# A change to a kernel

A Trainium2 kernel in raw Bass. Each change is traced through the code before it is run; then its result is given, and at the end why.

## The inputs

From the reference program:

~~~python
D_MODEL = 1024
BATCH = 1
SEQ = 1024
DEPTH = 1
HEAD_DIM = 64
ROPE_THETA = 10000.0
NORM_EPS = 1e-6
NEG_INF = -1e30
BIG = 1e4
NSA_HEADS = 8
NSA_KV_HEADS = 2
NSA_GROUP = NSA_HEADS // NSA_KV_HEADS
CMP_BLOCK = 32
CMP_STRIDE = 16
CMP_HIDDEN = 256
SLC_BLOCK = 64
SLC_TOPN = 8
SLC_LOCAL = 2
WINDOW = 512
NSA_QCHUNK = 64
DSA_HEADS = 8
IDX_HEADS = 4
IDX_DIM = 64
DSA_TOPK_MAX = 256
DSA_QCHUNK = 128
D_FF = -(-8 * D_MODEL // (3 * 256)) * 256
IN_SPLIT = (
    NSA_HEADS * HEAD_DIM,
    NSA_KV_HEADS * HEAD_DIM,
    NSA_KV_HEADS * HEAD_DIM,
    NSA_KV_HEADS * HEAD_DIM,
    NSA_KV_HEADS * HEAD_DIM,
    NSA_KV_HEADS * HEAD_DIM,
    NSA_KV_HEADS * HEAD_DIM,
    3 * NSA_HEADS,
    DSA_HEADS * HEAD_DIM,
    HEAD_DIM,
    HEAD_DIM,
    IDX_HEADS * IDX_DIM,
    IDX_DIM,
    IDX_HEADS,
    2 * D_MODEL,
)
D_IN = sum(IN_SPLIT)
kernel_name = 'hybrid_nsa_dsa_gated_block'
_drawn_inputs = setup_inputs
def setup_inputs(seed: int = 0) -> dict:
    key = jax.random.key(seed)
    ks = jax.random.split(key, 17)
    f32 = jnp.float32
    def w(k, shape, fan_in):
        return jax.random.normal(k, shape, f32) * fan_in ** -0.5
    def gain(k, shape):
        return 1.0 + 0.05 * jax.random.normal(k, shape, f32)
    return {
        'x': jax.random.normal(ks[0], (BATCH, SEQ, D_MODEL), f32),
        'norm_mix': gain(ks[1], (DEPTH, D_MODEL)),
        'w_in': w(ks[2], (DEPTH, D_MODEL, D_IN), D_MODEL),
        'cmp_pos_k': 0.1 * jax.random.normal(ks[3], (DEPTH, CMP_BLOCK, HEAD_DIM), f32),
        'cmp_w1_k': w(ks[4], (DEPTH, CMP_BLOCK * HEAD_DIM, CMP_HIDDEN), CMP_BLOCK * HEAD_DIM),
        'cmp_w2_k': w(ks[5], (DEPTH, CMP_HIDDEN, HEAD_DIM), CMP_HIDDEN),
        'cmp_pos_v': 0.1 * jax.random.normal(ks[6], (DEPTH, CMP_BLOCK, HEAD_DIM), f32),
        'cmp_w1_v': w(ks[7], (DEPTH, CMP_BLOCK * HEAD_DIM, CMP_HIDDEN), CMP_BLOCK * HEAD_DIM),
        'cmp_w2_v': w(ks[8], (DEPTH, CMP_HIDDEN, HEAD_DIM), CMP_HIDDEN),
        'w_branch_nsa': w(ks[9], (DEPTH, NSA_HEADS * HEAD_DIM, D_MODEL), NSA_HEADS * HEAD_DIM),
        'w_branch_dsa': w(ks[10], (DEPTH, DSA_HEADS * HEAD_DIM, D_MODEL), DSA_HEADS * HEAD_DIM),
        'w_out': w(ks[11], (DEPTH, D_MODEL, D_MODEL), D_MODEL),
        'norm_ffn': gain(ks[12], (DEPTH, D_MODEL)),
        'w_gate': w(ks[13], (DEPTH, D_MODEL, D_FF), D_MODEL),
        'w_up': w(ks[14], (DEPTH, D_MODEL, D_FF), D_MODEL),
        'w_down': w(ks[15], (DEPTH, D_FF, D_MODEL), D_FF),
        'norm_final': gain(ks[16], (D_MODEL,)),
    }
def setup_inputs(seed=0):
    import zlib
    import numpy as np
    out = dict(_drawn_inputs(seed))
    spreads = {}
    factors = {'norm_mix': 3.323, 'cmp_pos_k': 8.0, 'cmp_pos_v': 3.856, 'norm_ffn': 3.703}
    for name, (base, spread) in spreads.items():
        noise = np.random.default_rng([zlib.crc32(name.encode()), seed]).standard_normal(out[name].shape)
        drawn = base * np.exp(spread * noise) if base else spread * noise
        out[name] = __import__('jax').numpy.asarray(drawn.astype(out[name].dtype))
    for name, factor in factors.items():
        out[name] = (out[name] * factor).astype(out[name].dtype)
    return out
~~~

## The kernel

This version passes the check below. Parts that the changes do not touch are left out, as marked.

~~~python
from contextlib import ExitStack
import numpy as np
from concourse import mybir
F32 = mybir.dt.float32
F32R = mybir.dt.float32r
BF16 = mybir.dt.bfloat16
I32 = mybir.dt.int32
ALU = mybir.AluOpType
ACT = mybir.ActivationFunctionType
X = mybir.AxisListType.X
P = 128
HD = 64
NEG = -1e30
# ... lines 14 to 17 left out
def hybrid_block(nc, A, out, scratch):
    _, S, D = A["x"].shape
# ... lines 20 to 22 left out
    H, KV, G = 8, 2, 4
# ... lines 24 to 26 left out
    SLC, NSLC, TOPN = 64, S // 64, 8
# ... lines 28 to 46 left out
    def sb(stack, name, shape, dt=F32):
        return stack.enter_context(nc.sbuf_tensor(name, shape, dt))
# ... lines 49 to 65 left out
    v_slc = sb(mix, "v_slc", [P, NT, KV * HD])
    with ExitStack() as s:
        xsq = sb(s, "x_squares", [P, D])
    v_win = sb(mix, "v_win", [P, NT, KV * HD])
# ... lines 70 to 82 left out
    slcb = sb(mix, "slc_bias", [P, KV, S])
# ... lines 84 to 86 left out
    xTh = sb(one, "xTh", [P, KT, S], F32R)
    xTl = sb(one, "xTl", [P, KT, S], F32R)
    RAW, RING = 2, 4
    def ring_memory(stack, tag):
        raw = [sb(stack, f"{tag}_raw{n}", [P, 1024]) for n in range(RAW)]
        pairs = [[sb(stack, f"{tag}_{part}{n}", [P, 1024], F32R) for part in ("hi", "lo")] for n in range(RING)]
        return raw, [hi for hi, _ in pairs], [lo for _, lo in pairs]
    raw1, hi1, lo1 = ring_memory(one, "w1")
    zs = [sb(one, f"z{n}", [P, 512]) for n in range(2)]
    rot = sb(one, "rotated", [P, 512])
    ro = [sb(one, f"roped{n}", [P, 512]) for n in range(2)]
    blk = [sb(one, f"blocks{n}", [P, 8, P], F32R) for n in range(3)]
    kcvc = [sb(one, f"kcvc{n}", [P, 2 * P]) for n in range(3)]
    cosT = sb(one, "cosT", [P, NT, HD])
    sinT = sb(one, "sinT", [P, NT, HD])
    with ExitStack() as s:
        iqT = sb(s, "iqT", [P, IH, S], F32R)
        ikT = sb(s, "ikT", [P, 2, S], F32R)
    with ExitStack() as s:
        tq = [sb(s, f"turned{n}", [P, 8, P], F32R) for n in range(2)]
        gst = [sb(s, f"gate_out{n}", [P, 512]) for n in range(2)]
        tk_gt = sb(s, "above", [P, S])
        tk_eq = sb(s, "equal", [P, S])
        tk_cum = sb(s, "equal_so_far", [P, S])
    one.close()
    att = ExitStack()
    with ExitStack() as s:
        w2c = [sb(s, f"cmp_w2_{n}", [P, HH, 2, HD]) for n in "kv"]
        posc = [sb(s, f"cmp_pos_{n}", [P, CBLK]) for n in "kv"]
        xc = [sb(s, f"cmp_x_{n}", [P, JP, KV, 64]) for n in "kv"]
        hid_k = sb(s, "cmp_hid_k", [P, HH, KV * 64])
        hid_v = sb(s, "cmp_hid_v", [P, HH, KV, 2, 64])
    yTh, yTl, y_raw = {}, {}, {}
    for set_ in ("nsa", "dsa"):
        yTh[set_, 0] = sb(att, f"yTh0_{set_}", [P, KT // 2, HALF], F32R)
        yTl[set_, 0] = sb(att, f"yTl0_{set_}", [P, KT // 2, HALF], F32R)
        with ExitStack() as s:
            y_raw[set_] = sb(s, f"y_raw_{set_}", [P, KT // 2, HALF])
        yTl[set_, 1] = sb(att, f"yTl1_{set_}", [P, KT // 2, HALF], F32R)
    PT = 8
    with ExitStack() as s:
        pT = [sb(s, f"pT{n}", [P, 512]) for n in range(PT)]
    for set_ in ("nsa", "dsa"):
        yTh[set_, 1] = sb(att, f"yTh1_{set_}", [P, KT // 2, HALF], F32R)
    with ExitStack() as s:
        w1c = [sb(s, f"cmp_w1_{n}", [P, JP, HH * P]) for n in "kv"]
    kT = {a: sb(att, f"kT_{a}", [P, KV, 2, S], F32R) for a in ("win", "slc")}
    work = ExitStack()
    SR = 6
    s_sb = [sb(work, f"s{n}", [P, S]) for n in range(SR)]
# ... lines 137 to 143 stand in the diff
    r_wide = sb(work, "row_factors_wide", [P, H, HD])
    c_st = sb(work, "c_st", [P, 4, H])
    pg = sb(work, "p_group", [P, KV, 68])
    bs = sb(work, "blk_score", [P, KV, NSLC])
    rk = sb(work, "rank", [P, KV, NSLC])
# ... lines 149 to 155 stand in the diff
    sb(work, "skip_merged", [P, HALF + 2 * HALF])
# ... lines 157 to 163 stand in the diff
    NF = FT // 2
    late = ExitStack()
    raw2, hi2, lo2 = ring_memory(late, "w2")
    with ExitStack() as s:
        p1_odd = sb(s, "p1_odd", [P, 2, HALF])
        u2 = sb(s, "u2", [P, 2, HALF])
        u3 = sb(s, "u3", [P, 2, HALF])
        cg = {b: sb(s, f"gate_{b}", [P, HALF]) for b in ("22", "21")}
        a11_odd = sb(s, "a11_odd", [P, HALF])
        cg["12"] = sb(s, "gate_12", [P, HALF])
        cu = {b: sb(s, f"act_{b}", [P, HALF]) for b in ("22", "21", "12")}
        asum = {n: sb(s, f"act_sum{n}", [P, HALF]) for n in (1, 2, 4)}
    hrow = sb(late, "h", [P, NT, D])
    with ExitStack() as s:
        q1 = sb(s, "wd_11", [P, NF, HALF])
    bh = sb(late, "bh", [P, KT, HALF], F32R)
    bl = sb(late, "bl", [P, KT, HALF], F32R)
    with ExitStack() as s:
        act_raw = [sb(s, f"act_raw{n}", [P, HALF]) for n in range(6)]
    a1_odd = sb(late, "a1_odd", [P, 1024])
    a2_odd = sb(late, "a2_odd", [P, 1024])
    a21 = sb(late, "a21", [P, 1024])
    a22 = sb(late, "a22", [P, 1024])
    a11_even = sb(late, "a11_even", [P, HALF])
    p1_even = sb(late, "p1_even", [P, 2, HALF])
    with ExitStack() as s:
        ma = sb(s, "ma", [P, HALF])
        mb = sb(s, "mb", [P, HALF])
    ws = {n: sb(late, f"w_sum{n}", [P, 1024]) for n in (1, 2, 3)}
    with ExitStack() as s:
        gain2 = sb(s, "gain2", [P, D])
    with ExitStack() as s:
        u11_first = [sb(s, f"up_11_{n}", [P, HALF]) for n in range(2)]
    ws[4] = sb(late, "w_sum4", [P, 1024])
    with ExitStack() as s:
        mTh = sb(s, "mTh", [P, KT, S], F32R)
        mTl = sb(s, "mTl", [P, KT, S], F32R)
        squares = sb(s, "squares", [P, D])
        mf = [sb(s, f"merged{n}", [P, HALF]) for n in range(2)]
        gl = [sb(s, f"gates{n}", [P, 2, HALF]) for n in range(2)]
        xl = [gl[n][:, 0, :] for n in range(2)]
    with ExitStack() as s:
        q2 = sb(s, "wd_12", [P, NF, HALF])
        sb(s, "skip_wd", [P, HALF])
        q3 = sb(s, "wd_22", [P, NF, HALF])
    th, tl = {}, {}
    for b in ("T2", "T3", "T1", "T4", "B22"):
        th[b] = sb(late, f"{b}_hi", [P, KT // 2, HALF], F32R)
        tl[b] = sb(late, f"{b}_lo", [P, KT // 2, HALF], F32R)
    late.close()
# ... lines 214 to 462 left out
    bs_done, rank_done = sem("blk_score_done"), sem("rank_done")
    dve_seq, pool_seq = sem("dve_seq"), sem("pool_seq")
# ... lines 465 to 486 left out
    tt_ps, th_done, tl_done = sem("tt_ps"), sem("th"), sem("tl")
    a1_in, a2_in = [sem(f"a1_in{n}") for n in range(2)], [sem(f"a2_in{n}") for n in range(2)]
    a21_in, a22_in = sem("a21_in"), sem("a22_in")
    ws_done, wh_done, wl_done = sem("w_sums"), sem("wh"), sem("wl")
    f_ps, p1_done, s11_done, c11_done = sem("f_ps"), sem("p1_copied"), sem("silu_11"), sem("act_11")
    g11_done, u11_done, v_done = sem("gate_11"), sem("up_11"), sem("u2_and_p5")
    u2_done, u3_done = sem("u2"), sem("u3")
    c22_done, c21_done, c12_done = sem("c22"), sem("c21"), sem("c12")
    silu_done, prod_done, as_done = sem("silu"), sem("act"), sem("act_sums")
    st11 = [sem(f"stored_a11_{n}") for n in range(2)]
    st = {p_: sem(f"stored_p{p_}") for p_ in (2, 3, 4, 5, 6, 7)}
    ar_in = [sem(f"act_in{n}") for n in range(6)]
    q1_in, q2_in, q3_in = [sem(f"wd1_in{n}") for n in range(len(wd_pieces))], sem("wd2_in"), sem("wd3_in")
    ah_done, al_done, dh_done, dl_done, ds_done = sem("act_hi"), sem("act_lo"), sem("wd_hi"), sem("wd_lo"), sem("wd_sums")
    h_back = sem("h_back")
    k_ps, d_ps, d_done, out_ready, stored = sem("k_ps"), sem("d_ps"), sem("d_done"), sem("out_ready"), sem("stored")
    hg_done, half_ready, r_done = sem("half_by_gain"), sem("half_ready"), sem("row_factor")
    qD = {"nsa": scratch["q_nsa"], "dsa": scratch["q_dsa"]}
    kD = {"slc": scratch["k_slc"], "win": scratch["k_win"]}
    gD = scratch["gates"]
    hD, aD = scratch["h"], scratch["act"]
    for n in range(len(items1)):
        if n < NCH:
            ch, a = n // 4, n % 4
            w1.gone.append((w1.freed, 3 * ch + a + 1) if a < 3 else (z_ps, 8 * ch + 8))
        else:
            w1.gone.append((g_ps, 2 * (n - NCH) + 2))
    w2.gone = [(m_ps, m + 1) for m in m_last]
    frees = 0
    for n in range(2):
        w2.gone += [(w2.freed, frees + 1), (w2.freed, frees + 2), (w2.freed, frees + 3), (o_ps, NT * (n + 1))]
        frees += 3
    def u11(f):
        return u11_first[f] if f < 2 else cg["12"]
    def block_of(n):
        f, p_ = fseq[n]
        if p_ in (1, 2):
            return (a1 if p_ == 1 else a2)[f % 2]
        return a22 if p_ == 4 else ws[W_SUM[p_]]
    def tbank(g):
        b, j = tgroups[g]
        return (psA, psT)[j % 2][:, 0, :] if b == "B22" else (psA, psT)[g % 2][:, 2 + g // 2 % 2, :]
    def wd_of(name):
        return {"q1": q1, "q2": q2, "q3": q3}[name]
    def piece_of(k):
        return [n for n, (c, e) in enumerate(wd_pieces) if c <= k < e][0]
    sums_seq = [(q, k) for q, k in dseq if q in D_SUMS]
    sum_no = nth(sums_seq)
    block = ctx.enter_context(nc.Block())
    def tok(i):
        return slice(P * i, P * (i + 1))
# ... lines 538 to 544 stand in the diff
            for j in range(2):
                eng.tensor_tensor(
                    xc[n][HD * u:HD * (u + 1), 8 * j:8 * j + 8, g, 0:NW], src[:, u::2, j:j + NW],
                    posc[n][HD * g:HD * (g + 1), CSTR * j + u:CSTR * (j + 1):2].unsqueeze(2).to_broadcast([HD, 8, NW]),
                    ALU.add).then_inc(done, 1)
    def of_job(j):
        u, k, nk = jobs[j]
        return units[u], k, nk, nk * 2 * P
    def roped(q, col, w):
        return (kcvc[q % 3] if zsteps[q][0] == CMP and col == 0 else ro[q % 2])[:, col:col + w]
    @block.sync
    def _(sp):
        def load_x(i):
            if i >= XR:
                sp.wait_ge(xs_done, i - XR + 1)
            sp.dma_start(xr[i % XR][:], x_rows[i]).then_inc(x_in[i % XR], 16)
        load_x(0)
        w1.load(sp, 0)
        sp.dma_start(gain1[:], A["norm_mix"][0:1, :].to_broadcast([P, D])).then_inc(gain_in, 16)
        w1.load(sp, 1)
        load_x(1)
        load_x(2)
        load_x(3)
        sp.dma_start(cosT[:], A["rope_cos"].rearrange("(i p) d -> p i d", p=P)).then_inc(table_in, 16)
        sp.dma_start(sinT[:], A["rope_sin"].rearrange("(i p) d -> p i d", p=P)).then_inc(table_in, 16)
        w1.load(sp, 2)
        w1.load(sp, 3)
        load_x(4)
        load_x(5)
        w1.load(sp, 4)
        w1.load(sp, 5)
        load_x(6)
        load_x(7)
        def spill(q):
            c, i = zsteps[q]
            if c == IDX:
                return
            sp.wait_ge(zt_out, turned[q, 0] if c in (CMP, WKV) else turned[q, 1])
            n = spills[q] - 1
            t = tq[n % 2]
            if c in (QA, QB):
                dst, src = qD["nsa" if c == QA else "dsa"][i], t[:].rearrange("p b t -> p (b t)")
            else:
                dst, src = kD["slc" if c == CMP else "win"][:, :, tok(i)], t[:, 0:4, :]
            sp.dma_start(dst, src.bitcast(F32)).then_inc(spilled[n % 2], 16)
        for q in range(Z_STEPS + 4):
            if q < Z_STEPS:
                for n in load_at(q):
                    w1.load(sp, n)
            if q == Z_STEPS:
# ... lines 595 to 644 left out
        sp.wait_ge(bs_done, NT - TOPN // 2)
        sp.wait_ge(rank_done, NT - TOPN // 2)
# ... lines 647 to 658 left out
        sp.dma_start(gain2[:], A["norm_ffn"][0:1, :].to_broadcast([P, D])).then_inc(gain_in, 16)
# ... lines 660 to 757 left out
        for n in range(6, len(dseq)):
# ... lines 759 to 773 left out
            if n == H_AT + HT:
                sp.wait_ge(wl_done, NFS)
                sp.dma_start(gain2[:], A["norm_final"].rearrange("(a d) -> a d", a=1).to_broadcast([P, D]))\
# ... lines 777 to 795 left out
    def _(pool):
        total = [0]
        def made(ins):
            ins.then_inc(consts, 1)
            total[0] += 1
            pool.wait_ge(consts, total[0])
        def select(ap, keep, fill, first, per_row, pattern):
            made(pool.affine_select(out=ap, in_=ap, compare_op=keep, fill=fill, base=first,
                                    pattern=pattern, channel_multiplier=per_row))
        made(pool.memset(ident[:], 0.0))
        select(ident[:], ALU.not_equal, 1.0, 0, 1, [[-1, P]])
        made(pool.memset(causal[:], 0.0))
        select(causal[:, S - P:S], ALU.is_ge, NEG, 0, 1, [[-1, P]])
        made(pool.memset(winb[:], 0.0))
        select(winb[:, WIN:WIN + P], ALU.is_ge, NEG, 0, 1, [[-1, P]])
        select(winb[:, 0:P], ALU.is_gt, NEG, 0, -1, [[1, P]])
        made(pool.memset(cmpb[:], 0.0))
        select(cmpb[:], ALU.is_ge, NEG, 1 - CBLK, 1, [[P, NT], [-CSTR, 64]])
        def rope_cos(q):
            c, i = zsteps[q]
            pool.wait_ge(z_out, q + 1)
            if q == 0:
                pool.wait_ge(table_in, 32)
            if q >= 2:
                pool.wait_ge(bl_done, q - 1)
            if c == CMP and cmps[q] > 3:
                pool.wait_ge(zt_ps, turned[q - 3, 1])
            for col, n in ROPED[c]:
                w = n * HD
                last = nc.gpsimd.tensor_tensor(heads(roped(q, col, w), n), heads(zs[q % 2][:, col:col + w], n),
                                               cosT[:, i, :].unsqueeze(1).to_broadcast([P, n, HD]), ALU.mult)
            last.then_inc(cos_done, 1)
        for n in range(RING):
            w1.split_lo(pool, n)
        for q in range(Z_STEPS):
            front, behind = split_at(q)
            for n in front:
                w1.split_lo(pool, n)
            rope_cos(q)
            for n in behind:
                w1.split_lo(pool, n)
            if q == NT - 1:
                for n in (5, 6, 7):
                    w1.split_lo(pool, n)
        w1.split_lo(pool, NCH + 3)
        for g in range(G_STEPS):
            for n in w1.due(Z_STEPS + g, RING):
                w1.split_lo(pool, n)
        pool.wait_ge(g_ps, G_STEPS)
        pool.wait_ge(table_in, 16 * 6)
        pool.wait_ge(zt_out, len(turned))
        for n in range(2):
# ... lines 848 to 855 stand in the diff
            made(pool.memset(set_blk[:], BIG))
            select(set_blk[:], ALU.is_ge, NEG, 0, 1, [[P, NT], [-SLC, NSLC]])
            select(set_blk[:, :, 1:NSLC], ALU.is_gt, 0.0, 3 * SLC, -1, [[-P, NT], [SLC, NSLC - 1]])
            made(pool.memset(pg[:], 0.0))
            made(pool.memset(seen[:], 1.0))
            select(seen[:], ALU.is_ge, 0.0, 1 - CBLK, 1, [[0, 1]])
        seq = [0]
        def then(ins):
            ins.then_inc(pool_seq, 1)
            seq[0] += 1
            pool.wait_ge(pool_seq, seq[0])
        def block_scores(i):
            head = c_p[:].rearrange("p (a g) w -> p g a w", a=KV)
            then(nc.gpsimd.tensor_tensor(pg[:, :, 1:65], head[:, 0], head[:, 1], ALU.add))
            for g in range(2, G):
                then(nc.gpsimd.tensor_tensor(pg[:, :, 1:65], pg[:, :, 1:65], head[:, g], ALU.add))
            then(nc.gpsimd.tensor_tensor(bs[:], pg[:, :, 0:64:4], pg[:, :, 1:65:4], ALU.add))
            for k in (2, 3, 4):
                then(nc.gpsimd.tensor_tensor(bs[:], bs[:], pg[:, :, k:k + 64:4], ALU.add))
            then(nc.gpsimd.tensor_tensor(bs[:], bs[:], free_blk[:, i, :].unsqueeze(1).to_broadcast([P, KV, NSLC]), ALU.mult))
            nc.gpsimd.tensor_tensor(bs[:], bs[:], set_blk[:, i, :].unsqueeze(1).to_broadcast([P, KV, NSLC]), ALU.add)\
                .then_inc(bs_done, 1)
        def block_bias(i):
            n, w = 2 * (i + 1), P * (i + 1)
            pool.wait_ge(rank_done, i - TOPN // 2 + 1)
            pool.wait_ge(s_done, ND + 16 * i)
            for a in range(KV):
                last = nc.gpsimd.tensor_copy(slcb[:, a, 0:w].rearrange("p (j s) -> p j s", s=SLC),
                                      rk[:, a, 0:n].unsqueeze(2).to_broadcast([P, n, SLC]))
            then(last)
            for a in range(KV):
                last = nc.gpsimd.tensor_tensor(slcb[:, a, w - P:w], slcb[:, a, w - P:w], causal[:, S - P:S], ALU.add)
            last.then_inc(sb_done, 1)
        for u in range(STEPS6):
            if u in X_AT:
                n, r = X_AT.index(u) // 2, X_AT.index(u) % 2
                lows, wides = sum(1 for v in range(u) if y_of(v - 1)), sum(1 for v in range(u) if tile_of(v, R_LAG))
                if lows:
                    pool.wait_ge(yl_done, lows)
                if wides:
                    pool.wait_ge(wide_done, wides)
                windows(nc.gpsimd, n, r, (cx_k, cx_v)[n])
                pool.wait_ge((cx_k, cx_v)[n], 4 * (r + 1))
            if u == MASKS_AT:
                block_masks()
            i = cmp_tile(u, C_MAX)
            if i is not None:
                pool.wait_ge(cm_done, i + 1)
                nc.gpsimd.tensor_tensor(c_s[:], c_s[:], c_st[:, 0, :].unsqueeze(2).to_broadcast([P, H, 64]), ALU.subtract)\
                    .then_inc(cs_out, 1)
            i = cmp_tile(u, C_RECIP)
            if i is not None:
                pool.wait_ge(cr_done, i + 1)
                then(nc.gpsimd.tensor_tensor(c_p[:], c_p[:], c_st[:, 2, :].unsqueeze(2).to_broadcast([P, H, 64]), ALU.mult))
                nc.gpsimd.tensor_tensor(c_s[:], c_p[:], nsa_gate[:, i, 0:H].unsqueeze(2).to_broadcast([P, H, 64]), ALU.mult)\
                    .then_inc(cp_done, 1)
                if i >= TOPN // 2:
                    block_scores(i)
            i = cmp_tile(u - 2, C_RANK)
            if i is not None and i >= TOPN // 2:
                block_bias(i)
            if tile_of(u, R_LAG):
                a, i = tile_of(u, R_LAG)
                t = t6[a, i]
                r = psum_r[:, BR[a], i, :].unsqueeze(2).to_broadcast([P, H, HD])
# ... lines 921 to 925 left out
                else:
                    branch = 1 if a == "slc" else 2
                    gate = nsa_gate[:, i, H * branch:H * (branch + 1)].unsqueeze(2).to_broadcast([P, H, HD])
                    nc.gpsimd.tensor_tensor(r_wide[:], r, gate, ALU.mult).then_inc(wide_done, 1)
# ... lines 930 to 970 left out
        for n in range(len(dseq)):
# ... lines 972 to 976 left out
            if q == 6 and HALF_AT < k <= HALF_AT + HT:
# ... lines 978 to 980 left out
                nc.gpsimd.tensor_tensor(hrow[:, i, HALF:D], hrow[:, i, HALF:D], gain2[:, HALF:D], ALU.mult).then_inc(hg_done, 1)
    @block.scalar
    def _(act):
# ... lines 984 to 1020 left out
        def block_hi(q):
# ... lines 1022 to 1028 left out
            for col, b in KBLK[c]:
                last = a_.copy(t[:, b, :].rearrange("p (r d) -> p r d", r=2),
                               r[:, col:col + HD].unsqueeze(1).to_broadcast([P, 2, HD]))
# ... lines 1032 to 1117 left out
        for u in range(STEPS6):
            if u - 1 == CH_AT:
                act.wait_ge(t_ps, g6["ch", 0, 0] + 1)
                ps = psT[:, g6["ch", 0, 0] % 3, :].rearrange("p (n a g w) -> p n a g w", n=2, a=HH, g=KV)
                a_.activation(hid_k[:].rearrange("p a (g w) -> p a g w", g=KV), ps[:, 0], ACT.Gelu_apprx_tanh)
# ... lines 1123 to 1125 left out
            if u - 1 == CK_AT:
                act.wait_ge(t_ps, g6["ck", 0, 0] + 1)
                a_.copy(kcm[:, :, 0, :], psT[:, g6["ck", 0, 0] % 3, 0:P].rearrange("p (g w) -> p g w", g=KV))\
# ... lines 1129 to 1175 left out
            if i is not None:
                act.wait_ge(cs_out, i + 1)
                if i > TOPN // 2:
                    act.wait_ge(bs_done, i - TOPN // 2)
# ... lines 1180 to 1316 left out
    def _(pe):
# ... lines 1318 to 1470 left out
        for u in range(STEPS6):
# ... lines 1472 to 1522 left out
            if u == CK_AT:
# ... lines 1524 to 1528 left out
                for g in range(KV):
# ... lines 1530 to 1533 left out
            for g in range(KV):
# ... lines 1535 to 1680 left out
        last = 3
# ... lines 1682 to 1694 left out
    def _(dve):
        v_ = nc.vector
        seq = [0]
        def signal(ins):
            ins.then_inc(dve_seq, 1)
            seq[0] += 1
            return seq[0]
        def then(ins):
            ins.then_inc(dve_seq, 1)
            seq[0] += 1
            dve.wait_ge(dve_seq, seq[0])
        def rstd(st, c):
            then(v_.reciprocal(st[:, 3, c], st[:, 2, c]))
            then(v_.tensor_tensor(st[:, 4, c], st[:, 3, c], st[:, 3, c], ALU.mult))
            then(v_.tensor_tensor(st[:, 4, c], st[:, 4, c], st[:, 1, c], ALU.mult))
            then(v_.tensor_scalar(st[:, 4, c], st[:, 4, c], -0.5, 1.5, ALU.mult, ALU.add))
            then(v_.tensor_tensor(st[:, 3, c], st[:, 3, c], st[:, 4, c], ALU.mult))
        def x_scaled(i):
            c = slice(i, i + 1)
            dve.wait_ge(sq_done, i + 1)
            v_.tensor_scalar(stat[:, 1, c], stat[:, 0, c], 1.0 / D, EPS, ALU.mult, ALU.add).then_inc(var_done, 1)
# ... lines 1716 to 1722 left out
            v_.scalar_tensor_tensor(out=xs[i % 2][:], in0=xr[i % XR][:], scalar=stat[:, 3, c], in1=gain1[:],
                                    op0=ALU.mult, op1=ALU.mult).then_inc(xs_done, 1)
# ... lines 1725 to 1730 left out
        def rope(q):
# ... lines 1732 to 1743 left out
            for col, n in ROPED[c]:
                w = n * HD
                src, tmp = heads(z[:, col:col + w], n), heads(rot[:, col:col + w], n)
                for lo_, hi_ in ((0, HD // 2), (HD // 2, 0)):
                    sin = sinT[:, i, lo_:lo_ + HD // 2].unsqueeze(1).to_broadcast([P, n, HD // 2])
                    last = v_.tensor_tensor(tmp[:, :, lo_:lo_ + HD // 2], src[:, :, hi_:hi_ + HD // 2], sin, ALU.mult)
            then(last)
# ... lines 1751 to 1755 left out
        def block_lo(q):
# ... lines 1757 to 1763 left out
            for col, b in KBLK[c]:
                last = v_.tensor_tensor(t[:, b + 1, :].rearrange("p (r d) -> p r d", r=2),
                                        r[:, col:col + HD].unsqueeze(1).to_broadcast([P, 2, HD]),
                                        t[:, b, :].bitcast(F32).rearrange("p (r d) -> p r d", r=2), ALU.subtract)
            last.then_inc(bl_done, 1)
        def id_score(v):
            i, h = iunits[v]
            n = P * (i + 1)
            if v == 0:
                dve.wait_ge(consts, N_CONST1)
# ... lines 1774 to 1776 left out
            v_.scalar_tensor_tensor(out=score_of(i), in0=id_slot(v)[:, 0:n], scalar=iw[:, i, h:h + 1],
                                    in1=causal[:, S - n:S] if h == 0 else score_of(i),
                                    op0=ALU.mult, op1=ALU.add).then_inc(sc_done, 1)
# ... lines 1780 to 1795 left out
        def sign_bound():
            then(v_.tensor_scalar(bit_flip[:, R], count[:, R], float(TOPK), -1.0, ALU.is_lt, ALU.mult))
            then(v_.tensor_scalar(bit_try[:, R], bit_flip[:, R], 1 << 30, None, ALU.bitwise_xor))
        def bit_bound(bit):
            then(v_.tensor_scalar(bit_keep[:, R], count[:, R], float(TOPK), float(1 << bit), ALU.is_lt, ALU.mult))
            then(v_.scalar_tensor_tensor(out=bit_try[:, R], in0=bit_keep[:, R], scalar=(1 << bit) >> 1, in1=bit_try[:, R],
                                         op0=ALU.bitwise_or, op1=ALU.bitwise_xor))
        counted = []
        def one_count(n):
# ... lines 1805 to 1807 left out
            elif k >= 2:
                dve.wait_ge(dve_seq, counted[n - 2])
            threshold = 0.0 if bit == 31 else bit_try[:, k:k + 1].bitcast(F32)
            counted.append(signal(v_.tensor_scalar((tk_gt, tk_eq)[k % 2][:, 0:P * (TK[k] + 1)], score_of(TK[k]),
                                                   threshold, None, ALU.is_ge, ALU.add, accum_out=count[:, k:k + 1])))
            if k == NTK - 1:
                dve.wait_ge(dve_seq, counted[n])
                if bit == 31:
                    sign_bound()
                else:
                    bit_bound(bit)
        def selection():
            for n, i in enumerate(TK):
                w, t = P * (i + 1), bit_try[:, n:n + 1].bitcast(F32)
                v_.tensor_scalar(tk_gt[:, 0:w], score_of(i), t, None, ALU.is_gt, ALU.add, accum_out=count[:, n:n + 1])
                then(v_.tensor_scalar(tk_eq[:, 0:w], score_of(i), t, None, ALU.is_equal))
                v_.tensor_scalar(need[:, n:n + 1], count[:, n:n + 1], -1.0, float(TOPK), ALU.mult, ALU.add)
                then(v_.tensor_tensor_scan(tk_cum[:, 0:w], tk_eq[:, 0:w], tk_eq[:, 0:w], 0.0, ALU.add, ALU.max))
                then(v_.scalar_tensor_tensor(out=tk_eq[:, 0:w], in0=tk_cum[:, 0:w], scalar=need[:, n:n + 1],
                                             in1=tk_eq[:, 0:w], op0=ALU.is_le, op1=ALU.mult))
                then(v_.tensor_tensor(tk_gt[:, 0:w], tk_gt[:, 0:w], tk_eq[:, 0:w], ALU.add))
                last = v_.tensor_scalar(score_of(i), tk_gt[:, 0:w], 1.0, -NEG, ALU.subtract, ALU.mult)
                last.then_inc(tk_done, 1)
                dve.wait_ge(tk_done, n + 1)
        PASSES, IN_STEP, BEHIND_PAIR = 32 * NTK, {QB: 2, CMP: 4, WKV: 1, QA: 2}, {QB: 3, CMP: 6, WKV: 1, QA: 4}
        def some_counts(room):
            for n in range(len(counted), min(PASSES, len(counted) + room)):
                one_count(n)
        for q in range(NT, Z_STEPS + 1):
            if q < Z_STEPS:
                rope(q)
            if q > NT:
                block_lo(q - 1)
            if q < Z_STEPS and q not in PAIRED:
                c, i = zsteps[q]
                some_counts(BEHIND_PAIR[c] if i == 1 else 2 if i == NT - 1 else IN_STEP[c])
        some_counts(PASSES)
        selection()
        def cmp_bias(i, g):
            dve.wait_ge(t_ps, g6["cs", i, g] + 1)
            if i == 0 and g == 0:
                dve.wait_ge(consts, N_CONST6)
            part = psT[:, g6["cs", i, g] % 3, :].rearrange("p (h a w) -> p h a w", h=G, a=2)
            out = c_s[:, G * g:G * (g + 1), :]
            then(v_.tensor_tensor(out, part[:, :, 1, :], cmpb[:, i, :].unsqueeze(1).to_broadcast([P, G, 64]), ALU.add))
            v_.tensor_tensor(out, part[:, :, 0, :], out, ALU.add).then_inc(t_dve, 1)
        def cmp_max(i):
            dve.wait_ge(t_dve, dve_took["cs", i, 1])
            v_.tensor_reduce(c_st[:, 0, :], c_s[:], X, ALU.max).then_inc(cm_done, 1)
        def cmp_sum(i):
            dve.wait_ge(ce_done, i + 1)
            return signal(v_.tensor_reduce(c_st[:, 1, :], c_p[:], X, ALU.add))
        def cmp_recip(i):
            dve.wait_ge(dve_seq, c_summed[i])
            if i == 0:
                then(v_.reciprocal(c_st[:, 2, :], c_st[:, 1, :]))
                v_.tensor_scalar(c_st[:, 2, :], c_st[:, 2, :], seen[:, 0:1], None, ALU.mult).then_inc(cr_done, 1)
# ... lines 1865 to 1890 stand in the diff
            if a == "win":
                bias = winb[:, WIN + P - w:WIN + P]
            elif a == "slc" and 2 * (i + 1) > TOPN:
                bias = slcb[:, h // G, 0:w]
                dve.wait_ge(sb_done, i - TOPN // 2 + 1)
            elif a == "dsa" and i in sc_at:
                bias = score_of(i)
            else:
                bias = causal[:, S - w:S]
            dve.wait_ge(s_ps, u + 1)
            if u >= SR:
                dve.wait_ge(t_ps, g6["p", pair_jobs[u - SR], 0] + 1)
            v_.tensor_tensor_reduce(out=s_sb[u % SR][:, 0:w], in0=scores6(u), in1=bias, scale=-(HD ** -0.5),
                                    scalar=3e38, op0=ALU.add, op1=ALU.min,
                                    accum_out=nmax[:, BR[a], i, h:h + 1]).then_inc(s_done, 1)
        def row_factors(a, i):
            dve.wait_ge(p_done, units.index((a, i, H - 1)) + 1)
            v_.reciprocal(psum_r[:, BR[a], i, :], psum_p[:, BR[a], i, :]).then_inc(rows_done, 1)
        def scaled(a, i):
            t = t6[a, i]
            factors = psT[:, g6["r", a, i] % 3, :]
            dve.wait_ge(t_ps, g6["r", a, i] + 1)
            dve.wait_ge(acc_out, o6[a, i, 1] + 1)
            if a != "dsa":
                n = sums6[a, i]
                if n:
                    dve.wait_ge(y_done, n)
                v_.tensor_tensor(yt[:], factors, acc[t % 2][:], ALU.mult).then_inc(t_dve, 1)
            elif i < HT:
                y_free(dve, a, i)
                v_.tensor_tensor(y_of_tile(a, i)[:], factors, acc[t % 2][:], ALU.mult).then_inc(t_dve, 1)
            else:
                v_.tensor_tensor(y_late("dsa", i), heads(factors, 4), heads(acc[t % 2][:], 4), ALU.mult).then_inc(t_dve, 1)
        def cmp_out(i):
            dve.wait_ge(t_ps, g6["co", i, 0] + 1)
            y_free(dve, "slc", i)
            v_.tensor_copy(y_of_tile("slc", i)[:], psT[:, g6["co", i, 0] % 3, :]).then_inc(t_dve, 1)
        def chunks_lo(set_):
            for k in range(KT // 2):
                dve.wait_ge(yh_done, 2 * HT + chunks.index((set_, k)) + 1)
                v_.tensor_tensor(yTl[set_, 1][:, k, :], y_raw[set_][:, k, :], yTh[set_, 1][:, k, :].bitcast(F32), ALU.subtract)\
                    .then_inc(yc_lo, 1)
        def merged_lo(m):
            j, half = MSEQ[m]
            half = slice(HALF * half, HALF * (half + 1))
            dve.wait_ge(mh_done, m + 1)
            v_.tensor_tensor(mTl[:, j, half], mf[m % 2][:], mTh[:, j, half].bitcast(F32), ALU.subtract).then_inc(ml_done, 1)
        def merged(m):
            dve.wait_ge(m_ps, m + 1)
            dve.wait_ge(gl_in[m % 2], 32 * (m // 2 + 1))
            if m >= 1:
                dve.wait_ge(m_done, m)
            v_.tensor_tensor(ma[:], psA[:, 2 * (m % 2), :], gl[m % 2][:, 0, :], ALU.mult)
            then(v_.tensor_tensor(mb[:], psA[:, 2 * (m % 2) + 1, :], gl[m % 2][:, 1, :], ALU.mult))
            if m >= 2:
                dve.wait_ge(mh_done, m - 1)
                dve.wait_ge(ml_done, m - 1)
# ... lines 1948 to 1954 stand in the diff
                dve.wait_ge(ck_hi, 1)
                bank = psT[:, g6["ck", 0, 0] % 3, :]
                v_.tensor_tensor(kcm[:, :, 1, :], bank[:, 0:P].rearrange("p (g w) -> p g w", g=KV),
                                 kcm[:, :, 0, :].bitcast(F32), ALU.subtract)
                for g in range(KV):
                    for r in range(2):
                        rows = slice(HD * r, HD * (r + 1))
                        last = v_.tensor_copy(vbd[rows, g, HD * r:HD * (r + 1)], bank[rows, P + HD * g:P + HD * (g + 1)])
                last.then_inc(t_dve, 1)
            for g in range(KV):
                if cmp_tile(u, C_BIAS + g) is not None:
                    cmp_bias(cmp_tile(u, C_BIAS + g), g)
            if cmp_tile(u - 1, C_OUT) is not None:
                cmp_out(cmp_tile(u - 1, C_OUT))
            if tile_of(u, F_LAG):
                scaled(*tile_of(u, F_LAG))
            if at(u)[0]:
                unit_scores(u)
            for j in jobs_at[u]:
                (a, i, h), k, nk, w = of_job(j)
                if by_act(("p", j, 0)):
                    continue
                dve.wait_ge(t_ps, g6["p", j, 0] + 1)
                if j >= PT:
                    dve.wait_ge(pj_done, j - PT + 1)
                v_.tensor_copy(pT[j % PT][:, 0:w], psT[:, g6["p", j, 0] % 3, 0:w]).then_inc(t_dve, 1)
            if cmp_tile(u, C_MAX) is not None:
                cmp_max(cmp_tile(u, C_MAX))
            if cmp_tile(u, C_SUM) is not None:
                c_summed[cmp_tile(u, C_SUM)] = cmp_sum(cmp_tile(u, C_SUM))
            if cmp_tile(u, C_RECIP) is not None:
# ... lines 1986 to 1995 stand in the diff
            a, i, h = at(u - 2)
            if a and h == H - 1:
                row_factors(a, i)
            if u == M_AT[0] + 1:
                merged(0)
            for set_, first in CHUNK_AT.items():
                if u == first:
                    chunks_lo(set_)
        for m in range(1, M_STEPS):
            merged(m)
        merged_lo(M_STEPS - 1)
        def rooted(r, c, n, squares_done):
            dve.wait_ge(hq_done, squares_done)
            v_.tensor_scalar(hstat[:, r, 1, c], hstat[:, r, 0, c], 1.0 / D, EPS, ALU.mult, ALU.add).then_inc(hv_done, 1)
            dve.wait_ge(hv_done, n)
            dve.wait_ge(hd_done, n)
            rstd(hstat[:, r], c)
        def normed(i):
            dve.wait_ge(h_stored[i % HT], 16 * (i // HT + 1))
            v_.scalar_tensor_tensor(out=hrow[:, i, :], in0=hrow[:, i, :], scalar=hstat[:, 0, 3, i:i + 1], in1=gain2[:],
                                    op0=ALU.mult, op1=ALU.mult).then_inc(hn_done, 1)
        def h_lo(i):
            for g in range(2):
                n = 2 * i + g
                dve.wait_ge(hh_done, n + 1)
                v_.tensor_tensor(bl[:, 4 * g:4 * g + 4, tok(i)], psT[:, n % 4, :].rearrange("p (k t) -> p k t", k=4),
                                 bh[:, 4 * g:4 * g + 4, tok(i)].bitcast(F32), ALU.subtract).then_inc(hl_done, 1)
        def row_differences(j):
            a_, b_ = hrow[:, j, :], hrow[:, HT + j, :]
            dve.wait_ge(hn_done, HT + j + 1)
            dve.wait_ge(ht_ps, 2 * (j + 1))
            v_.tensor_tensor(a_[:, 0:512], b_[:, 0:512], a_[:, 0:512], ALU.subtract)
            v_.tensor_tensor(b_[:, 0:512], b_[:, 512:1024], b_[:, 0:512], ALU.subtract).then_inc(r1_done, 1)
        def weight_sum(f, n):
            A_, B_ = a1[f % 2], a2[f % 2]
            if f >= 1:
                dve.wait_ge(ws_done, 4 * f)
                dve.wait_ge(wl_done, fat[f - 1, {1: 5, 2: 6, 3: 7, 4: 3}[n]] + 1)
            elif n == 4:
                dve.wait_ge(hn_done, NT)
                dve.wait_ge(c11_done, 2)
            if n == 1:
                dve.wait_ge(a21_in, 32 * (f + 1))
                dve.wait_ge(a22_in, 32 * (f + 1))
                ins = v_.tensor_tensor(ws[1][:], a21[:], a22[:], ALU.add)
            elif n == 2:
                dve.wait_ge(a1_in[f % 2], 32 * (f // 2 + 1))
                dve.wait_ge(ws_done, 4 * f + 1)
                ins = v_.tensor_tensor(ws[2][:], ws[1][:], A_[:], ALU.subtract)
            elif n == 3:
                ins = v_.tensor_tensor(ws[3][:], A_[:], a21[:], ALU.subtract)
            else:
                dve.wait_ge(a2_in[f % 2], 32 * (f // 2 + 1))
                dve.wait_ge(ws_done, 4 * f + 2)
                ins = v_.tensor_tensor(ws[4][:], B_[:], ws[2][:], ALU.subtract)
            ins.then_inc(ws_done, 1)
        def act_product(f, b):
# ... lines 2053 to 2055 left out
            v_.tensor_tensor(cu[b][:], cg[b][:], cu[b][:], ALU.mult).then_inc(prod_done, 1)
        def act_first(f):
            dve.wait_ge(s11_done, f + 1)
            dve.wait_ge(u11_done, f + 1)
            v_.tensor_tensor(a11[f % 2][:], a11[f % 2][:], u11(f)[:], ALU.mult).then_inc(c11_done, 1)
# ... lines 2061 to 2077 left out
        def scaled_out(i):
            v_.scalar_tensor_tensor(out=hrow[:, i, :], in0=hrow[:, i, :], scalar=hstat[:, 1, 3, i:i + 1],
                                    in1=gain2[:], op0=ALU.mult, op1=ALU.mult).then_inc(out_ready, 1)
# ... lines 2081 to 2219 left out
        then(v_.tensor_scalar(hstat[:, 0, 1, later], hstat[:, 0, 0, later], 1.0 / D, EPS, ALU.mult, ALU.add))
# ... lines 2221 to 2224 left out
        def variance(b):
            c = slice(HT + b, HT + b + 1)
            dve.wait_ge(hq_done, 2 * NT + b + 1)
            v_.scalar_tensor_tensor(out=hstat[:, 1, 1, c], in0=hstat[:, 1, 0, c], scalar=1.0 / D, in1=hstat[:, 0, 1, c],
                                    op0=ALU.mult, op1=ALU.add).then_inc(hv_done, 1)
        def last_rstd(b):
# ... lines 2231 to 2233 left out
            then(v_.reciprocal(st[:, 3, c], st[:, 2, c]))
            then(v_.tensor_tensor(st[:, 4, c], st[:, 3, c], st[:, 3, c], ALU.mult))
            then(v_.tensor_tensor(st[:, 4, c], st[:, 4, c], st[:, 1, c], ALU.mult))
            then(v_.tensor_scalar(st[:, 4, c], st[:, 4, c], -0.5, 1.5, ALU.mult, ALU.add))
            v_.tensor_tensor(st[:, 3, c], st[:, 3, c], st[:, 4, c], ALU.mult).then_inc(r_done, 1)
            dve.wait_ge(r_done, b + 1)
        def half_out(b):
            i = HT + b
            v_.scalar_tensor_tensor(out=hrow[:, i, 0:HALF], in0=hrow[:, i, 0:HALF], scalar=hstat[:, 1, 3, i:i + 1],
                                    in1=gain2[:, 0:HALF], op0=ALU.mult, op1=ALU.mult).then_inc(out_ready, 1)
# ... lines 2244 to 2277 left out
~~~

## The check

Each version is built for the chip and then run in the instruction-level simulator with its race detector on. The run must end, and the outputs must be finite and agree with the reference within bounds. A version can fail by a data race, a semaphore race, a deadlock, NaN or inf, wrong values, a read of memory that it has not written, or a refusal by the build. The simulator fills memory that was never written with NaN and refuses most reads of bytes that still belong to an earlier tile. The race detector takes semaphore waits and drains, with what follows from them, as order. Queue order serves between TensorE's matmuls and transposes, except in the row-tile case below; on another engine it does not order a compute instruction's write after an earlier compute instruction's read, whatever the distance. It also counts as data races, when nothing orders them, two engines on one PSUM bank and 32-partition quadrant, reads included; two matmuls from different row tiles of one tiling mode into one bank and quadrant; and two Pool instructions in which different Q7 cores both read or both write the same 16 partitions, the cores being counted from each operand's start partition. A wait on an engine's compute instruction covers its earlier compute instructions. Most reads of SBUF or PSUM bytes last written under another tensor's name are refused, padding included.

## Change 1, to the kernel above

~~~diff
--- before.py
+++ after.py
@@ -137,7 +137,10 @@
     qt = [sb(work, f"q{n}", [P, H, P], F32R) for n in range(2)]
     kcm = sb(work, "k_cmp", [P, KV, 2, 64], F32R)
     vbd = sb(work, "v_cmp", [P, KV, P])
-    cmp_b = sb(work, "cmp_equal", [P, KV, NSLC, NSLC])
+    top8 = sb(work, "blk_top8", [P, KV, TOPN])
+    n_above = sb(work, "blk_count_above", [P, KV])
+    above, equal, nth_eq, below = (sb(work, f"blk_{n}", [P, KV, NSLC]) for n in ("above", "equal", "nth_equal", "below"))
+    sb(work, "skip_blk", [P, KV * NSLC * NSLC - KV * (TOPN + 1 + 4 * NSLC)])
     ya = [sb(work, f"ya{n}", [P, H * HD]) for n in range(2)]
     acc = [sb(work, f"acc{n}", [P, H * HD]) for n in range(2)]
     yt = sb(work, "ytmp", [P, H * HD])
@@ -149,7 +152,7 @@
     free_blk = sb(work, "blk_free", [P, NT, NSLC])
     set_blk = sb(work, "blk_set", [P, NT, NSLC])
     seen = sb(work, "row_sees_window", [P, 1])
-    lower = sb(work, "lower_index", [P, NSLC, NSLC])
+    sb(work, "skip_index", [P, NSLC * NSLC])
     nmax = sb(work, "nmax", [P, 3, NT, H])
     psum_p = sb(work, "psum_p", [P, 3, NT, H])
     psum_r = sb(work, "psum_r", [P, 3, NT, H])
@@ -157,7 +160,6 @@
     c_s = sb(work, "c_s", [P, H, 64])
     c_p = sb(work, "c_p", [P, H, 64])
     c_pT = sb(work, "c_pT", [P, 4, P])
-    cmp_a = sb(work, "cmp_above", [P, KV, NSLC, NSLC])
     work.close()
     att.close()
     mix.close()
@@ -538,7 +540,7 @@
     def heads(ap, n):
         return ap.rearrange("p (h d) -> p h d", h=n)
     N_CONST1 = 9
-    N_CONST6 = N_CONST1 + 2 + 11
+    N_CONST6 = N_CONST1 + 2 + 9
     def windows(eng, n, u, done):
         for g in range(KV):
             src = kcvcT[HD * g:HD * (g + 1), n, :].rearrange("p (c s) -> p s c", s=CSTR)
@@ -848,8 +850,6 @@
             made(pool.memset(xc[n][:, :, :, NW:64], 0.0))
         def block_masks():
             pool.wait_ge(tk_done, len(TK))
-            made(pool.memset(lower[:], 1.0))
-            select(lower[:], ALU.is_gt, 0.0, 0, 0, [[1, NSLC], [-1, NSLC]])
             made(pool.memset(free_blk[:], 1.0))
             select(free_blk[:], ALU.is_ge, 0.0, -2 * SLC, 1, [[P, NT], [-SLC, NSLC]])
             made(pool.memset(free_blk[:, :, 0:1], 0.0))
@@ -1865,26 +1865,28 @@
             else:
                 dve.wait_ge(cp_done, i)
                 v_.reciprocal(c_st[:, 2, :], c_st[:, 1, :]).then_inc(cr_done, 1)
-        def block_compare(i):
+        def block_top(i):
             dve.wait_ge(bs_done, i - TOPN // 2 + 1)
             for a in range(KV):
-                other = bs[:, a, :].unsqueeze(1).to_broadcast([P, NSLC, NSLC])
-                own = bs[:, a, :].unsqueeze(2).to_broadcast([P, NSLC, NSLC])
-                v_.tensor_tensor(cmp_a[:, a], other, own, ALU.is_gt)
-                last = v_.tensor_tensor(cmp_b[:, a], other, own, ALU.is_equal)
+                last = v_.max(out=top8[:, a, :], in_=bs[:, a, :])
             return signal(last)
-        def block_tied(i):
-            dve.wait_ge(dve_seq, compared[i])
+        def block_marked(i):
+            dve.wait_ge(dve_seq, topped[i])
+            least = top8[:, :, TOPN - 1:TOPN].to_broadcast([P, KV, NSLC])
+            v_.tensor_tensor(equal[:], bs[:], least, ALU.is_equal)
+            v_.tensor_tensor(below[:], bs[:], least, ALU.is_lt)
+            then(v_.tensor_tensor(above[:], bs[:], least, ALU.is_gt))
+            then(v_.tensor_reduce(n_above[:], above[:], X, ALU.add))
             for a in range(KV):
-                last = v_.tensor_tensor(cmp_b[:, a], cmp_b[:, a], lower[:], ALU.mult)
-            then(last)
-            return signal(v_.tensor_tensor(cmp_a[:], cmp_a[:], cmp_b[:], ALU.add))
+                last = v_.tensor_tensor_scan(nth_eq[:, a, :], equal[:, a, :], equal[:, a, :], n_above[:, a:a + 1], ALU.add, ALU.max)
+            return signal(last)
         def block_ranked(i):
-            dve.wait_ge(dve_seq, compared[i])
+            dve.wait_ge(dve_seq, marked[i])
             if i > TOPN // 2:
                 dve.wait_ge(sb_done, i - TOPN // 2)
-            then(v_.tensor_reduce(rk[:], cmp_a[:], X, ALU.add))
-            v_.tensor_scalar(rk[:], rk[:], TOPN - 0.5, NEG, ALU.is_gt, ALU.mult).then_inc(rank_done, 1)
+            then(v_.scalar_tensor_tensor(out=equal[:], in0=nth_eq[:], scalar=TOPN + 0.5, in1=equal[:], op0=ALU.is_gt, op1=ALU.mult))
+            then(v_.tensor_tensor(below[:], below[:], equal[:], ALU.add))
+            v_.tensor_scalar(rk[:], below[:], NEG, None, ALU.mult).then_inc(rank_done, 1)
         def unit_scores(u):
             a, i, h = at(u)
             w = P * keys_of(a, i)[1]
@@ -1948,7 +1950,7 @@
             v_.tensor_tensor(mf[m % 2][:], ma[:], mb[:], ALU.add).then_inc(m_done, 1)
             if m >= 1:
                 merged_lo(m - 1)
-        c_summed, compared = {}, {}
+        c_summed, topped, marked = {}, {}, {}
         for u in range(STEPS6):
             if u - 1 == CK_AT:
                 then(v_.memset(vbd[:], 0.0))
@@ -1986,10 +1988,10 @@
                 cmp_recip(cmp_tile(u, C_RECIP))
             i = cmp_tile(u, C_RANK)
             if i is not None and i >= TOPN // 2:
-                compared[i] = block_compare(i)
+                topped[i] = block_top(i)
             i = cmp_tile(u - 1, C_RANK)
             if i is not None and i >= TOPN // 2:
-                compared[i] = block_tied(i)
+                marked[i] = block_marked(i)
             i = cmp_tile(u - 2, C_RANK)
             if i is not None and i >= TOPN // 2:
                 block_ranked(i)
~~~

### Trace

1. The hunks in order.
   - Allocation: `cmp_b` goes; `top8`, `n_above`, `above`, `equal`, `nth_eq`, `below` and a filler `skip_blk` come.
   - `lower` becomes the filler `skip_index`.
   - `cmp_a`, the last tensor of `work`, goes.
   - `N_CONST6` falls by 2.
   - `block_masks` loses a memset and a select on semaphore `consts`.
   - The three DVE stages of block ranking are rewritten, touching `bs`, `top8`, `rk`, `dve_seq`, `bs_done`, `sb_done` and `rank_done`.
   - `compared` becomes `topped` and `marked`, with matching call sites. No PSUM bank is touched.

2. Layout. `cmp_b` had 2·16·16 = 512 floats. The new set is `top8` 16, `n_above` 2, four tensors of 32 each = 128, and `skip_blk` 512 − 2·(8+1+64) = 366. The sum is 16+2+128+366 = 512 floats, 2048 bytes, so `ya` and everything behind it keep their addresses if tensors are packed tightly. `n_above` is 8 bytes and `skip_blk` 1464 bytes. Would an allocator that rounds to 32 bytes shift `ya` by 32? It would give 64+32+512+1472 = 2080. The total still fits, because 2048 bytes at the end are gone. Whether such rounding exists is not shown, and the Trainium skill does not say. If it does, overlaps between `late` tensors and `work` tensors move by 32 bytes; this stays a small residual risk. `skip_index` holds 256 floats, as `lower` did.

3. The constant count. Before the Z steps: `ident` 2, `causal` 2, `winb` 3, `cmpb` 2, which is 9 = `N_CONST1`. Then `xc` memsets for n = 0, 1 give 2. `block_masks` now has `free_blk` memset, select, memset (3), `set_blk` memset and two selects (3), `pg` 1, `seen` 2, which is 9. The total 9+2+9 equals the new `N_CONST6`, so `dve.wait_ge(consts, N_CONST6)` is reached exactly when `seen` is ready. The printed code has no remaining reader of `lower`.

4. Old meaning. The rank of block r is the count of others larger plus the equal ones where `lower` is 1, i.e. r − c > 0, a lower index. Rank above 7.5 gets NEG. New meaning: `v_.max` gives the eight largest of 16 values, descending, duplicates kept; `top8[..., 7:8]` is the 8th. `above` counts those strictly larger, at most 7. Does the scan number ties correctly? With initial n_above, state = (equal + state) max equal. Since state ≥ 0, this is n_above plus the running count of equals. A tied block is kept while that number is ≤ 8; `is_gt` 8.5 times `equal` marks the rest. Example: values with 6 above and ties at blocks 3, 5, 9: numbers 7, 8, 9, so block 9 is dropped. The old ranks were 6, 7, 8, the same drop. With 7 above and no tie the number is 8, kept.

5. Special values. Ranking runs only for i ≥ 4, rows t ≥ 512, where blocks 0 to 8 are visible, so at least nine values differ from NEG and the 8th largest is never −1e30. At i = 7 up to 16 are visible. At most three blocks carry BIG (block 0 and two local), and their exact ties are all in `above`. `below` and marked `equal` exclude each other, so their sum is 0 or 1, and `below * NEG` is −0.0 or −1e30, finite, as the earlier `is_gt`, `mult` gave. No NaN arises.

6. Operand legality. `max` takes `bs[:, a, :]`, 16 fp32 elements, and writes 8. `least` is [P,2,1] broadcast with a zero step in the last dimension, an input only. The scan's initial value is a [P,1] fp32 pointer in SBUF. All SBUF operands start at partition 0, so the different-quadrant hang of the Trainium skill's Vector engine page cannot occur. `tensor_reduce` from [P,2,16] to [P,2] over X has the shape form of `cmp_sum`. The `scalar_tensor_tensor` has an immediate, and its in-place operand matches element for element. The scan signature follows the call in `selection`.

7. Read after write on DVE. The vector page states that its DRAIN does not protect a same-engine read after write, so each edge needs a wait.
   - `top8`: `wait_ge(dve_seq, topped[i])`, on the a = 1 instruction, covers a = 0 too.
   - `equal`, `below`, `above`: the last of the three is in `then`, which covers the first two.
   - `n_above`: `then` on the reduce before the scan uses it as a pointer.
   - `nth_eq`: `wait_ge(dve_seq, marked[i])`.
   - `equal` after marking and `below` after adding: both `then`.
   Every byte read is written under its own name first, both halves a = 0, 1 included.

8. Write after read across tiles. The final `tensor_scalar` reads `below` and increments only `rank_done`; does DVE overwrite `below` in tile i+1 unprotected? `block_marked(i+1)` begins with `wait_ge(dve_seq, topped[i+1])`, whose instruction is issued after ranking tile i when tiles are more than two steps apart, and such a wait covers earlier instructions. `top8` readers of tile i are covered by the `then` on `above`. `above` and `n_above` readers are covered by `then` and by the wait on `marked`. In-place `equal` in ranking follows both scans through `marked[i]`.

9. The moved read: `bs` is now also read one step later. Pool rewrites `bs` for tile i+1 in `block_scores`, after `pool.wait_ge(cr_done, i + 2)`, raised by DVE's `cmp_recip(i+1)`. If that is issued after `block_marked(i)`, the order follows. `cmp_tile`'s spacing and the C_ constants are in left-out lines. The single `c_s`, `c_p`, `c_st` buffers and `pool.wait_ge(s_done, ND + 16 * i)` point to many steps per tile, while `block_bias(i)` waits `rank_done` on Pool itself. Only a spacing barely above the RECIP to RANK distance would break it.

10. `rk` is still written only after `sb_done` i − 4, Pool's signal for the previous tile. For i = 4 no reader exists. The removed `then` on `rk` guarded a read that is gone. `rank_done` still rises once per tile, four in all, matching `NT - TOPN // 2` on SP.

11. Reuse by `late`. The bytes of old `cmp_b` are now read until ranking ends rather than until the tied stage. SP waits `rank_done` at its full 4, and that increment sits on the last reader of `below`, covering `bs`, `equal` and `nth_eq`. Which `late` tensor lies there, and writes to it by other engines, are not shown.

12. Deadlock. `topped[i]`, `marked[i]` are set one step before use, and each dve_seq value waited on belongs to an earlier DVE instruction. No new cross-engine wait appears.

13. Weighing. Selection is identical in value, counts agree and every new buffer is ordered. The riskiest new access is the later read of `bs` against Pool's rewrite, closed by `pool.wait_ge(cr_done, i + 1)` for the next tile, given wide tile spacing. Next comes the 8-byte tensor's effect on addresses. The forecast is a pass.

Verdict before the run: it passes the check (chance of passing: 82 in 100).

### Result

The version passed the check. It also gave the right result on a Trainium2 chip.

## Why change 1 passed

A near version deadlocked:

~~~text
DeadlockException: Deadlock detected!
simulate(): machine quiescent with 26 timeline(s) still parked — deadlock:
  core 0 I-1426: parked on SemWait { wait: SyncWait { sync_type: semaphore, id: 158, ant_name: Some("cmp_max"), wait_mode: sem_ge_imm, wait_value: Some(1), wait_reg: None }, receive_overhead_ns: 35 }
  core 0 I-16667: parked on SemWait { wait: SyncWait { sync_type: semaphore, id: 110, ant_name: Some("consts"), wait_mode: sem_ge_imm, wait_value: Some(22), wait_reg: None }, receive_overhead_ns: 7 }
[cut]
~~~

From that version to this one:

~~~diff
--- before.py
+++ after.py
@@ -541,5 +541,5 @@
         return ap.rearrange("p (h d) -> p h d", h=n)
     N_CONST1 = 9
-    N_CONST6 = N_CONST1 + 2 + 11
+    N_CONST6 = N_CONST1 + 2 + 9
     def windows(eng, n, u, done):
         for g in range(KV):
~~~

The change removes two Pool instructions that signalled `consts`: `made(pool.memset(lower[:], 1.0))` and the `select` after it. The printed Pool code now gives 9 increments before the Z steps, 2 for `xc`, and 9 in `block_masks`: `free_blk` 3, `set_blk` 3, `pg` 1, `seen` 2. The total is 20, which `N_CONST6 = N_CONST1 + 2 + 9` matches.

The rule comes from the code: a `wait_ge` passes only once the semaphore has reached that value, and on `consts` each increment adds 1. The near version kept `+ 11`. Its message shows I-16667 parked on `consts` with `wait_value: Some(22)`, two more than Pool ever gives. That is `dve.wait_ge(consts, N_CONST6)` in `cmp_bias(0, 0)`. The other parked wait, on `cmp_max` for 1, is likely Pool's `pool.wait_ge(cm_done, i + 1)` for tile 0. DVE never reaches `cmp_max(0)`, so Pool cannot go on.

The new ranking keeps the old choice. The scan starts at `n_above` and numbers the ties in index order, and the mark at `TOPN + 0.5` drops those past the eighth. Each DVE read after a write stands behind a `then` or a `dve_seq` wait on `topped[i]` or `marked[i]`.

The trace in hindsight. The forecast was right. Step 3 decided it: 9+2+9 = 20 recounts correctly and is the count the near version missed. Steps 4 and 5 rightly close the tie order and the special values. 

Step 9 rested on left-out spacing constants and inferred wide tile spacing; step 11 left the `late` neighbours unseen; step 2 left a possible rounding of small tensors open. The pass shows that the simulator found no race or stale read from any of these, without showing which spacing or rounding holds. The correct output on the chip agrees with this but does not by itself prove an order.

To carry over. When a change deletes instructions that signal a shared counting semaphore, recount every remaining increment up to each wait and compare the sum with the constant waited for, here 20 against `N_CONST6`.
